# A change to a kernel

A Trainium2 kernel in Tile. Each change is traced through the code before it is run; then its result is given, and at the end why.

## The inputs

From the reference program:

~~~python
D_MODEL = 1024
BATCH = 1
SEQ = 256
DEPTH = 2
HEAD_DIM = 64
RWKV_HEADS = 8
RWKV_DIM = RWKV_HEADS * HEAD_DIM
DECAY_LORA = 64
ICLR_LORA = 64
GATE_LORA = 128
GA_Q_HEADS = 8
GA_KV_HEADS = 2
WA_Q_HEADS = 8
WA_KV_HEADS = 2
WINDOW = 128
BLOCK = 128
GRID_W = 64
ROPE_THETA = 10000.0
D_FF = 2816
N_BRANCH = 3
NORM_EPS = 1e-6
LNX_EPS = HEAD_DIM * 1e-5
NEG_INF = -1e30
RWKV_SPLITS = (RWKV_DIM, RWKV_DIM, RWKV_DIM, DECAY_LORA, DECAY_LORA, ICLR_LORA, ICLR_LORA, GATE_LORA)
RWKV_COLS = 3 * RWKV_DIM + 2 * DECAY_LORA + 2 * ICLR_LORA + GATE_LORA
GA_COLS = (GA_Q_HEADS + 2 * GA_KV_HEADS) * HEAD_DIM
WA_COLS = (WA_Q_HEADS + 2 * WA_KV_HEADS) * HEAD_DIM
GATE_COLS = N_BRANCH * D_MODEL
IN_COLS = RWKV_COLS + GA_COLS + WA_COLS + GATE_COLS
kernel_name = 'hybrid_rwkv7_axial_gqa_swa_macaron'
~~~

The reference program's inputs, by name, type and shape:

~~~text
x: float32 [1, 256, 1024]
ffn1_norm: float32 [2, 1024]
ffn1_w_up: float32 [2, 1024, 5632]
ffn1_w_down: float32 [2, 2816, 1024]
mix_norm: float32 [2, 1024]
w_in: float32 [2, 1024, 6528]
rwkv_mu: float32 [2, 1920]
rwkv_w0: float32 [2, 2, 512]
rwkv_w2: float32 [2, 2, 64, 512]
rwkv_a0: float32 [2, 2, 512]
rwkv_a2: float32 [2, 2, 64, 512]
rwkv_g2: float32 [2, 128, 512]
rwkv_k_k: float32 [2, 512]
rwkv_k_a: float32 [2, 512]
rwkv_r_k: float32 [2, 8, 64]
rwkv_lnx_g: float32 [2, 512]
rwkv_lnx_b: float32 [2, 512]
ga_q_norm: float32 [2, 64]
ga_k_norm: float32 [2, 64]
wa_sink: float32 [2, 8]
w_o_rwkv: float32 [2, 512, 1024]
w_o_ga: float32 [2, 512, 1024]
w_o_wa: float32 [2, 512, 1024]
w_out: float32 [2, 1024, 1024]
ffn2_norm: float32 [2, 1024]
ffn2_w_up: float32 [2, 1024, 5632]
ffn2_w_down: float32 [2, 2816, 1024]
final_norm: float32 [1024]
~~~

## The kernel

This version passes the check below. Parts that the changes do not touch are left out, as marked.

~~~python
from contextlib import ExitStack
import numpy as np
import concourse.bass as bass
import concourse.tile as tile
from concourse import mybir
F32 = mybir.dt.float32
F32R = mybir.dt.float32r
AF = mybir.ActivationFunctionType
ALU = mybir.AluOpType
AX = mybir.AxisListType
PSUM = bass.MemoryType.PSUM
D = 1024
S = 256
DFF = 2816
EPS = 1e-6
NRAW, NHI, NLO = 4, 4, 4
class Net:
    def __init__(self, ctx, tc, a, out):
        self.tc, self.nc, self.a, self.out = tc, tc.nc, a, out
        nc = tc.nc
        self.base = ctx.enter_context(tc.tile_pool(name="base", bufs=1))
        self.wp = ctx.enter_context(tc.tile_pool(name="wp", bufs=1))
        self.ps = ctx.enter_context(tc.tile_pool(name="ps", bufs=4, space=PSUM))
        b = self.base
        self.x = b.tile([128, 2, D], F32, name="x_res")
        self.hT = [b.tile([128, 8, S], F32R, name=f"hT{i}") for i in range(2)]
# ... lines 27 to 33 stand in the diff
            for j in range(2):
# ... lines 35 to 40 stand in the diff
        c = 0
        for s in srcs:
            shp = s.shape
            n = 1
            for d in shp[1:]:
                n *= d
            dst = raw[:, c:c + n]
            if len(shp) == 3:
                dst = dst.rearrange("p (k c) -> p k c", k=shp[1])
            nc.sync.dma_start(out=dst, in_=s)
            c += n
        hi = self.wp.tile([128, 1024], F32R, name="w_hi", tag="w_hi", bufs=NHI)
        lo = self.wp.tile([128, 1024], F32R, name="w_lo", tag="w_lo", bufs=NLO)
        nc.scalar.activation(hi[:, :c], raw[:, :c], AF.Copy)
# ... lines 55 to 61 stand in the diff
        mm(out, xh, wl, start=False, stop=False)
        mm(out, xl, wh, start=False, stop=stop)
    def acc(self, shape, name):
        return self.ps.tile(shape, F32, name=name, tag="acc", bufs=4)
    def bank(self, shape, name):
        return self.ps.tile(shape, F32, name=name, tag="aux", bufs=4)
    def split_T(self, src, n, dst, k0, ts, scale=1.0):
        nc = self.nc
        for j in range(0, n, 4):
# ... lines 71 to 77 stand in the diff
        nc = self.nc
        nc.scalar.activation(hi, pv, AF.Copy, scale=scale)
        if scale == 1.0:
            nc.vector.tensor_tensor(lo, pv, hi.bitcast(F32), ALU.subtract)
        else:
            nc.vector.scalar_tensor_tensor(lo, pv, scale, hi.bitcast(F32), ALU.mult, ALU.subtract)
    def gain(self, src, alloc):
        t = alloc()
        self.nc.sync.dma_start(out=t[:, 0:D], in_=src.unsqueeze(0).to_broadcast([128, D]))
        return t
    def normed(self, t, g):
        nc = self.nc
        h = g[:, D * (t + 1):D * (t + 2)]
        ss = self.wp.tile([128, 1], F32, name="ss", tag="ss", bufs=2)
        rs = self.wp.tile([128, 1], F32, name="rs", tag="rs", bufs=2)
        nc.scalar.activation(h, self.x[:, t, :], AF.Square, accum_out=ss)
        nc.gpsimd.tensor_scalar(ss, ss, 1.0 / D, EPS, ALU.mult, ALU.add)
# ... lines 95 to 97 left out
    def norm_T(self, t, g):
        self.split_T(self.normed(t, g), 8, self.hT, 0, slice(128 * t, 128 * t + 128))
    def store(self, t, g):
        self.nc.sync.dma_start(out=self.out[0, 128 * t:128 * t + 128, :], in_=self.normed(t, g))
    def follow(self, nxt, alloc):
        g = self.gain(nxt, alloc)
        last = len(nxt.shape) == 1 and nxt is self.a["final_norm"]
        return (lambda t: self.store(t, g)) if last else (lambda t: self.norm_T(t, g))
    def down(self, yT, w, nk, scale, then, tail=4):
        nc = self.nc
        acc = [[self.acc([128, 512], f"dn{t}{h}") for h in range(2)] for t in range(2)]
        held = []
        for k in range(nk):
            u = self.unit(w[128 * k:128 * k + 128, :])
            if k >= nk - tail:
                held.append((k, u))
                continue
            for t in range(2):
                for h in range(2):
                    self.mm3(acc[t][h], yT, k, slice(128 * t, 128 * t + 128), u, slice(512 * h, 512 * h + 512), k == 0, False)
        for t in range(2):
            for h in range(2):
                for k, u in held:
                    self.mm3(acc[t][h], yT, k, slice(128 * t, 128 * t + 128), u, slice(512 * h, 512 * h + 512), k == 0, k == nk - 1)
                xs = self.x[:, t, 512 * h:512 * h + 512]
                nc.vector.scalar_tensor_tensor(xs, acc[t][h], scale, xs, ALU.mult, ALU.add)
            then(t)
    def ffn(self, l, which, nxt, head=None, then=None):
        nc, a, tc = self.nc, self.a, self.tc
        wu, wd = a[f"{which}_w_up"][l], a[f"{which}_w_down"][l]
        with tc.tile_pool(name="ffn", bufs=1) as fp:
# ... lines 129 to 135 left out
            for g in range(6):
# ... lines 137 to 139 left out
                def one(kind, first):
                    res = [self.acc([128, 512], f"up{kind}{t}") for t in range(2)]
                    units = []
                    for kp in range(4):
                        rows = slice(256 * kp, 256 * kp + 256)
                        if kind < 2:
                            c0 = DFF * kind + 512 * g
                            u = self.unit(wu[rows, c0:c0 + 512].rearrange("(k p) c -> p k c", p=128))
                        else:
                            u = self.unit(*[wu[256 * kp + 128 * kk:256 * kp + 128 * kk + 128, :].rearrange("p (two c) -> p two c", two=2)[:, :, 2560:] for kk in range(2)])
                        units.append(u)
                        if not first:
                            for kk in range(2):
                                for t in range(2):
                                    k = 2 * kp + kk
                                    self.mm3(res[t], self.hT, k, slice(128 * t, 128 * t + 128), u, slice(512 * kk, 512 * kk + 512), k == 0, k == 7)
                    if first:
                        for t in range(2):
                            for k in range(8):
                                self.mm3(res[t], self.hT, k, slice(128 * t, 128 * t + 128), units[k // 2], slice(512 * (k % 2), 512 * (k % 2) + 512), k == 0, k == 7)
                    return res
                if g < 5:
                    gate = one(0, g == 0)
                    up = one(1, False)
                    gs, us = slice(0, 512), slice(0, 512)
                else:
                    gate = up = one(2, False)
                    gs, us = slice(0, 256), slice(256, 512)
                for t in range(2):
                    sg, av = sgv[0][(2 * g + t) % 3], sgv[1][(2 * g + t) % 3]
                    nc.scalar.activation(sg[:, :ng], gate[t][:, gs], AF.Silu)
# ... lines 171 to 176 stand in the diff
QKV0, GATE0 = 1920, 3456
def load_consts(n):
    nc, a, b = n.nc, n.a, n.base
    n.mask = b.tile([128, 128], F32, name="mask")
    n.eye2 = b.tile([128, 64], F32, name="eye2")
    n.bones = b.tile([128, 128], F32, name="bones")
    hl = b.tile([128, 4], F32, name="hsel")
    n.hsel, n.lane = hl[:, 0:2], hl[:, 2:4]
# ... lines 185 to 187 left out
class Mixer:
    def __init__(self, n, l, mp):
        self.n, self.l, self.mp, self.nc, self.a = n, l, mp, n.nc, n.a
        for x in ("w2", "a2", "g2", "par", "c1", "c2", "wa0h", "kah", "ka1"):
            setattr(self, x, getattr(n, x))
    def t(self, shape, name, tag=None, bufs=1, dt=F32):
        return self.mp.tile(shape, dt, name=name, tag=tag or name, bufs=bufs)
    @staticmethod
    def load_params(n, l):
        nc, a, b = n.nc, n.a, n.base
        if l == 0:
            n.w2, n.a2, n.g2 = (b.tile([128, 512], F32, name=x) for x in ("w2", "a2", "g2"))
            n.par = b.tile([128, R_N], F32, name="par")
# ... lines 201 to 203 left out
        prow = n.wp.tile([128, 1024], F32, name="prow", tag="w_raw", bufs=NRAW)[:R_N, :128]
        r = 0
        for nm, k in PARTS:
            src = a[nm][l]
            if len(src.shape) == 2:
                src = src.rearrange("h c -> (h c)")
            nc.scalar.dma_start(out=prow[r:r + k, :], in_=src.rearrange("(n p) -> n p", p=128))
            r += k
        nc.scalar.dma_start(out=n.w2, in_=a["rwkv_w2"][l].rearrange("d j c -> (d j) c"))
# ... lines 213 to 219 stand in the diff
        v(n.c1, par[:, 0:15], -1.0, 1.0, ALU.mult, ALU.add)
        v(n.c2, par[:, 0:15], 0.5, None, ALU.mult)
        v(n.wa0h, par[:, 15:31], 0.5, None, ALU.mult)
        v(n.kah, par[:, R_KA:R_KA + 4], 0.5, None, ALU.mult)
        v(n.ka1, par[:, R_KA:R_KA + 4], -0.5, 1.0, ALU.mult, ALU.add)
    def proj(self, c0, first=False, lo=None):
        n, w = self.n, self.a["w_in"][self.l]
        res = [n.acc([128, 512], f"pj{t}") for t in range(2)]
        units = []
        for kp in range(4):
            u = n.unit(w[256 * kp:256 * kp + 256, c0:c0 + 512].rearrange("(k p) c -> p k c", p=128), lo_engine=lo)
            units.append(u)
            if not first:
                for kk in range(2):
                    for t in range(2):
                        k = 2 * kp + kk
                        n.mm3(res[t], n.hT, k, slice(128 * t, 128 * t + 128), u, slice(512 * kk, 512 * kk + 512), k == 0, k == 7)
        if first:
            for t in range(2):
                for k in range(8):
                    n.mm3(res[t], n.hT, k, slice(128 * t, 128 * t + 128), units[k // 2], slice(512 * (k % 2), 512 * (k % 2) + 512), k == 0, k == 7)
        return res
    def qkv(self):
        nc = self.nc
        att = self.t([128, 16 * 256], "att", tag="Z")
        self.qk = att[:, 0:3072].rearrange("p (t c) -> p t c", t=2)
        split = self.t([128, 8 * 256], "qkT", tag="merged", dt=F32R)
        self.kT = split[:, 0:1024].rearrange("p (i k s) -> p i k s", i=2, k=2)
# ... lines 248 to 251 left out
        self.P = [at2[:, 1664 + 512 * i:2176 + 512 * i].rearrange("p (t s) -> p t s", t=2) for i in range(4)]
# ... lines 253 to 258 left out
        self.PT = [at3[:, 704 + 512 * i:1216 + 512 * i].rearrange("p (t s) -> p t s", t=2) for i in range(2)]
        self.sq = at3[:, 704:1344]
        self.rope.append(at3[:, 1728:1984].rearrange("p (i t c) -> p i t c", i=2, t=2))
# ... lines 262 to 277 left out
        for i in range(3):
            r = self.proj(QKV0 + 512 * i, first=(i == 0))
            for t in range(2):
                nc.scalar.activation(self.qk[:, t, 512 * i:512 * i + 512], r[t], AF.Copy)
    def attention(self, kind):
        nc, n = self.nc, self.n
        V = nc.vector
        o = 768 * kind
        qk = self.qk
        if kind == 0:
            ss = self.sm[:, 0:20].rearrange("p (t h) -> p t h", t=2)
            rs = self.sm[:, 20:40].rearrange("p (t h) -> p t h", t=2)
            for t in range(2):
                nc.scalar.activation(self.sq, qk[:, t, 0:640], AF.Square)
                V.tensor_reduce(ss[:, t], self.sq.rearrange("p (h c) -> p h c", c=64), AX.X, ALU.add)
            nc.gpsimd.tensor_scalar(self.sm[:, 0:20], self.sm[:, 0:20], 1.0 / 64, EPS, ALU.mult, ALU.add)
            nc.gpsimd.tensor_tensor(self.sm[:, 20:40], self.sm[:, 0:20], n.mhalf[:, 0:1].to_broadcast([128, 20]), ALU.pow)
        for t in range(2):
            x = qk[:, t, o:o + 640]
# ... lines 297 to 307 left out
            for h0, h1, C, Sn in secs:
                m = h1 - h0
                for r in range(nr):
                    for h in range(2):
                        dst = slice(32 * r + f * h, 32 * r + f * h + f)
                        src = slice(32 * r + f * (1 - h), 32 * r + f * (1 - h) + f)
                        V.tensor_tensor(t2h[:, h0:h1, dst], xh[:, h0:h1, src], Sn[:, dst].unsqueeze(1).to_broadcast([128, m, f]), ALU.mult)
            V.tensor_tensor(xh[:, 8:10, :], xh[:, 8:10, :], secs[-1][2].unsqueeze(1).to_broadcast([128, 2, 64]), ALU.mult)
            V.tensor_tensor(x[:, 512:640], x[:, 512:640], self.t2[:, 512:640], ALU.add)
            V.tensor_tensor(x[:, 0:512], t1, self.t2[:, 0:512], ALU.add)
            if kind == 0:
                V.tensor_tensor(xh, xh, rs[:, t].unsqueeze(2).to_broadcast([128, 10, 64]), ALU.mult)
# ... lines 320 to 326 stand in the diff
            nc.scalar.activation(self.kT[E[0], 0, kv, :], src, AF.Copy)
            nc.scalar.activation(self.kT[E[1], 0, kv, :], src, AF.Copy)
            for i in range(2):
                V.tensor_tensor(self.kT[E[i], 1, kv, :], src, self.kT[E[0], 0, kv, :].bitcast(F32), ALU.subtract)
        yT = [self.t([128, 4, S], f"yT{i}", tag=f"yT{i}", bufs=2, dt=F32R) for i in range(2)]
        self.yT[kind] = yT
        sm = self.sm
# ... lines 334 to 340 stand in the diff
                nc.scalar.activation(q[ep, e, :], p[ep, :256], AF.Copy)
                V.tensor_tensor(q[eo, e, :], p[ep, :256], q[ep, e, :].bitcast(F32), ALU.subtract)
        def soft(h):
            pr, e, kv = h // 2, h % 2, h // 4
            sc = n.bank([128, 2, 256], "sc")
# ... lines 346 to 352 stand in the diff
            c = 40 + 8 * (h % 4)
            mx, nm, den = sm[:, c:c + 2], sm[:, c + 2:c + 4], sm[:, c + 4:c + 6]
            V.tensor_reduce(mx, sc, AX.X, ALU.max)
            if kind == 1:
                V.scalar_tensor_tensor(nm, mx, 0.125, self.sink[:, h:h + 1].to_broadcast([128, 2]), ALU.mult, ALU.max)
# ... lines 358 to 360 left out
            P = self.P[h % 4]
            for t in range(2):
                nc.scalar.activation(P[:, t, :], sc[:, t, :], AF.Exp, scale=0.125, bias=nm[:, t:t + 1], accum_out=den[:, t:t + 1])
            if kind == 1:
                es = sm[:, c + 6:c + 8]
                nc.scalar.activation(es, nm, AF.Exp, bias=self.sink[:, h:h + 1])
                V.tensor_tensor(den, den, es, ALU.add)
            V.reciprocal(den, den)
            for t in range(2):
                V.tensor_scalar(P[:, t, :], P[:, t, :], den[:, t:t + 1], None, ALU.mult)
        def pv(pr):
            kv = pr // 2
            for e in range(2):
                P = self.P[(2 * pr + e) % 4]
# ... lines 375 to 386 stand in the diff
        soft(1)
        for pr in range(4):
            if pr < 3:
                qsplit(pr + 1)
                soft(2 * pr + 2)
                yield
                soft(2 * pr + 3)
            pv(pr)
            yield
    def rwkv_begin(self):
        nc, n, w = self.nc, self.n, self.a["w_in"][self.l]
        self.RKV = self.t([128, 3, 4, S], "RKV")
        self.LG = self.t([128, 3, S], "LG")
        scr = self.t([128, 520], "projpad", tag="gth", bufs=2)
        pad = [scr[:, 260 * i:260 * i + 258] for i in range(2)]
        scr2 = self.t([128, 512], "projsum", tag="kas", bufs=2)
# ... lines 403 to 407 left out
    def rwkv_proj(self, g):
        nc, n, w = self.nc, self.n, self.a["w_in"][self.l]
        if True:
            nch = 3 if g == 3 else 4
            wd = 128 * nch
            acc = [n.acc([128, 512], f"rk{j}") for j in range(nch)]
            units = []
            for kp in range(4):
                u = n.unit(w[256 * kp:256 * kp + 256, 512 * g:512 * g + wd].rearrange("(k p) c -> p k c", p=128))
                units.append(u)
            for kp in range(4):
                for j in range(nch):
# ... lines 420 to 426 stand in the diff
                        mm(o, wl, n.hT[0][:, k, :], start=False, stop=(k == 7))
            for j in range(nch):
                ch = 4 * g + j
                dst = self.LG[:, j, :] if g == 3 else self.RKV[:, g, j, :]
                i = self.npad = self.npad + 1
                p = self.pads[i % 2]
                nc.scalar.activation(p[:, 1:257], acc[j][:, :S], AF.Copy)
                nc.scalar.activation(dst, acc[j][:, :S], AF.Copy, scale=self.c1[:, ch:ch + 1])
                tt = self.shts[i % 2]
                nc.gpsimd.tensor_tensor(tt, p[:, 0:256], p[:, 2:258], ALU.add)
                nc.vector.scalar_tensor_tensor(dst, tt, self.c2[:, ch:ch + 1], dst, ALU.mult, ALU.add)
    def lora_act(self):
        nc = self.nc
        nc.scalar.activation(self.LG[:, 0, :], self.LG[:, 0, :], AF.Tanh)
        nc.scalar.activation(self.LG[:, 2, :], self.LG[:, 2, :], AF.Tanh, scale=0.5)
        nc.vector.tensor_scalar(self.LG[:, 2, :], self.LG[:, 2, :], 0.5, 0.5, ALU.mult, ALU.add)
    def head_rsqrt(self, sq, npair, mul, add, floor, nm):
        nc, n = self.nc, self.n
        sp = n.bank([128, 512], "hs")
# ... lines 446 to 452 stand in the diff
        rb = nm.rearrange("p (h c) -> p h c", c=64)
        nc.scalar.activation(rb, ss[:, :2 * W].unsqueeze(2).to_broadcast([128, 2 * W, 64]), AF.Copy)
        banks = []
        for p0 in range(0, npair, 2):
# ... lines 457 to 463 stand in the diff
        nc = self.nc
        self.kkh = self.t([128, 4, S], "kkh")
        scr = self.t([128, 2048], "kkscr", tag="bk8")
        sq = scr[:, 0:1024].rearrange("p (a s) -> p a s", a=4)
        for p in range(4):
            nc.scalar.activation(self.kkh[:, p, :], self.RKV[:, 1, p, :], AF.Copy, scale=self.par[:, R_KK + p:R_KK + p + 1])
        nc.scalar.activation(sq, self.kkh, AF.Square)
        banks = self.head_rsqrt(sq, 4, 1.0, 1e-24, True, scr[:, 1024:2048])
# ... lines 472 to 474 left out
    def prep(self, hf):
        nc, n = self.nc, self.n
        V = nc.vector
        ps = slice(2 * hf, 2 * hf + 2)
        r, k = (self.RKV[:, i, ps, :] for i in range(2))
        for d in range(2):
            def R(x):
                return (x if d == 0 else x[:, :, ::-1]).rearrange("p a (c t) -> p a c t", c=4)
            ds = slice(64 * d, 64 * d + 64)
            wp, ap = n.bank([128, 2, S], "lw"), n.bank([128, 2, S], "la")
            sw = self.t([128, 2, 4, 65], "sw")
            th = self.t([128, 2, S], "tha")
            nc.gpsimd.memset(sw[:, :, :, 0:1], 0.0)
# ... lines 488 to 495 stand in the diff
            V.tensor_scalar(sw[:, :, :, 1:65], sw[:, :, :, 1:65], 1.0, None, ALU.add)
            flat = sw.rearrange("p a c t -> p (a c t)")
            cs = flat
            V.tensor_tensor_scan(cs, n.scanm, flat, 0.0, ALU.mult, ALU.add)
            E1 = self.t([128, 2, 4, 65], "E1")
            Wi = self.t([128, 2, 4, 64], "Wi")
            nc.scalar.activation(E1.rearrange("p a c t -> p (a c t)"), cs, AF.Exp, scale=-0.5 * KAP)
            nc.scalar.activation(Wi, cs.rearrange("p (a c t) -> p a c t", a=2, c=4)[:, :, :, 1:65], AF.Exp, scale=0.5 * KAP)
            yield
            if d == 0:
                kk = self.kkh[:, ps, :]
                self.BK = self.t([128, 16, 2, 64], "BK", tag="bk8")
                self.ARV = self.t([128, 16, 3, 64], "ARV")
                self.kas = self.t([128, 2, S], "kas", bufs=2)
                self.Wc = self.t([128, 2, 2, 4], "Wc", bufs=2)
            nc.gpsimd.tensor_copy(self.Wc[:, d], E1[:, :, :, 64])
            gs = slice(8 * d, 8 * d + 8)
            g4 = lambda x: x.rearrange("p (a c) t -> p a c t", a=2)
            V.tensor_tensor(g4(self.ARV[:, gs, 0, :]), R(r), E1[:, :, :, 1:65], ALU.mult)
            for e in range(2):
                eh = slice(64 * e, 64 * e + 64)
                V.scalar_tensor_tensor(g4(self.ARV[eh, gs, 1 + e, :]), R(kk)[eh], -2.0, E1[eh, :, :, 0:64], ALU.mult, ALU.mult)
            kd = self.t([128, 2, S], "kd")
            for pp in range(2):
                p = 2 * hf + pp
                V.tensor_scalar(kd[:, pp, :], th[:, pp, :], self.kah[:, p:p + 1], self.ka1[:, p:p + 1], ALU.mult, ALU.add)
            if d == 0:
                nc.gpsimd.tensor_copy(self.kas, kd)
            else:
                nc.gpsimd.tensor_tensor(self.kas, self.kas, kd[:, :, ::-1], ALU.add)
            kd4 = kd.rearrange("p a (c t) -> p a c t", c=4)
            th4 = th.rearrange("p a (c t) -> p a c t", c=4)
            V.tensor_tensor(kd4, R(k), kd4, ALU.mult)
            V.scalar_tensor_tensor(th4, th4, 1.0, Wi, ALU.add, ALU.mult)
            for e in range(2):
                eh = slice(64 * e, 64 * e + 64)
                V.tensor_tensor(g4(self.BK[eh, gs, e, :]), R(kk)[eh], th4[eh], ALU.mult)
                nc.gpsimd.tensor_tensor(g4(self.BK[eh, gs, 1 - e, :]), kd4[eh], Wi[eh], ALU.mult)
            yield
    def prep_v(self, hf):
        nc = self.nc
        v = self.RKV[:, 2, 2 * hf:2 * hf + 2, :]
        for d in range(2):
            x = (v if d == 0 else v[:, :, ::-1]).rearrange("p a (c t) -> p a c t", c=4)
            gs = slice(8 * d, 8 * d + 8)
            for e in range(2):
                eh = slice(64 * e, 64 * e + 64)
# ... lines 543 to 549 stand in the diff
        Z = self.t([128, 2, 16, 128], "Zt", tag="Z")
        E = [slice(0, 64), slice(64, 128)]
        for q in range(4):
            for e in range(2):
                b = n.bank([128, 4, 128], "Lp")
                for c in range(4):
                    g = 4 * q + c
                    mm(b[:, c, :], BK[E[e], g].rearrange("p a t -> p (a t)"), ARV[E[e], g, 0:2 + e:1 + e, :], start=True, stop=True)
# ... lines 558 to 574 stand in the diff
        for e in range(2):
            for b in range(2):
                p0 = 64 * e + 32 * b
                V.transpose(sol[p0:p0 + 32], LA[p0:p0 + 32, e, :, 32 * b:32 * b + 32].rearrange("p g (u t) -> p t u g", u=2))
        Df = scr[:, 512:768]
        Dm = Df.rearrange("p (t s) -> p t s", t=16)
        V.scalar_tensor_tensor(Dm, sol[:, :, 0:16], n.lane[:, 0:1], sol[:, :, 16:32], ALU.mult, ALU.add)
        stmp = scr[:, 768:832]
        for s in range(1, 15):
            m = 15 - s
# ... lines 585 to 591 stand in the diff
        TD = blk(2).rearrange("p (g t) -> p g t", g=16)
        V.transpose(TD.rearrange("p g (u t) -> p t u g", u=2), sol)
        Tn = self.t([128, 16, 32], "Tn", tag="kd")
        V.transpose(Tn, TD)
        Q = [(e, b, slice(64 * e + 32 * b, 64 * e + 32 * b + 32)) for b in range(2) for e in range(2)]
        Gt = blk(0).rearrange("p (g t) -> p g t", g=16)
        gp = n.bank([128, 16, 32], "gp")
        for g in range(16):
# ... lines 600 to 605 stand in the diff
                mm(tp[p, g, :], Gt[p, g, :], TD[p, g, :], start=True, stop=True)
        T2 = blk(3).rearrange("p (g t) -> p g t", g=16)
        V.scalar_tensor_tensor(T2, TD, 2.0, tp, ALU.mult, ALU.add)
        Tn = self.t([128, 16, 32], "Tn", tag="kd")
        V.transpose(Tn, T2)
# ... lines 611 to 616 stand in the diff
            for e in range(2):
# ... lines 618 to 630 stand in the diff
                for e in range(2):
# ... lines 632 to 637 stand in the diff
                for e in range(2):
                    mm(b[E[e], c, :], TT[E[e], 4 * q + c, :], Z[E[e], e, 4 * q + c, :], start=True, stop=True)
# ... lines 640 to 645 stand in the diff
                for e in range(2):
                    mm(b[E[e], c, :], Z[E[e], e, 4 * q + c, 64:128], LR[E[e], e, 4 * q + c, :], start=True, stop=True)
# ... lines 648 to 654 stand in the diff
            for e in range(2):
                for q in range(4):
                    g = 4 * q + c
                    mm(b[E[e], q, :], LR[:, e, g, 64:128], Z[:, e, g, 0:64], start=True, stop=(c == 0))
                    if c:
                        mm(b[E[e], q, :], ARV[E[e], g, 1, :], Ss[c][E[e], q, :], start=False, stop=True)
# ... lines 661 to 666 stand in the diff
            for e in range(2):
                for c in range(4):
                    for pp in range(2):
                        q = 2 * d + pp
                        g = 4 * q + c
                        o = b[E[e], pp, c, :]
                        mm(o, Z[:, e, g, 0:64], LR[:, e, g, 0:64], start=True, stop=(c == 0))
# ... lines 674 to 697 stand in the diff
            V.tensor_scalar(y[:, pp, :], y[:, pp, :], self.par[:, R_LG + p:R_LG + p + 1], self.par[:, R_LB + p:R_LB + p + 1], ALU.mult, ALU.add)
            V.scalar_tensor_tensor(bon[:, pp, :], r[:, pp, :], self.par[:, R_RK + p:R_RK + p + 1], k[:, pp, :], ALU.mult, ALU.mult)
        nc.gpsimd.tensor_tensor(bon, bon, kas, ALU.mult)
        bb = n.bank([128, 2, S], "bonp")
        gb = n.bank([128, 2, S], "gatep")
        for pp in range(2):
# ... lines 704 to 741 stand in the diff
        self.rwkv_begin()
        A, B, P = self.attention(0), self.attention(1), self.prep(0)
        self.rwkv_proj(3)
        go(A)
        self.lora_act()
        go(P)
        go(A, 1)
        self.rwkv_proj(1)
        go(A, 2)
        self.kk_norm()
        self.rwkv_proj(0)
        go(A, 2)
        go(B)
        go(P, 2)
        go(A, 9)
        self.rwkv_proj(2)
        go(B, 3)
        go(P)
        go(B, 9)
        go(P, 9)
# ... lines 762 to 781 stand in the diff
def consts():
    c = {}
    f = np.float32
    c["c_ident"] = np.eye(128, dtype=f)
    s, t = np.meshgrid(np.arange(64), np.arange(64), indexing="ij")
# ... lines 787 to 793 left out
    sc = np.ones((8, 65), f)
    sc[:, 0] = 0.0
    c["c_scan"] = np.tile(sc.reshape(1, 520), (128, 1))
    tok = np.arange(S)
    def tab(pos, dim):
        inv = (f(10000.0) ** (-np.arange(0, dim, 2, dtype=f) / f(dim))).astype(f)
        ang = pos.astype(f)[:, None] * inv[None, :]
        cs, sn = np.cos(ang).astype(f), np.sin(ang).astype(f)
        return np.concatenate([cs, cs], 1), np.concatenate([-sn, sn], 1)
# ... lines 803 to 810 left out
def network(tc, a, out):
    with ExitStack() as ctx:
# ... lines 813 to 815 left out
        for l in range(2):
            n.ffn(l, "ffn1", a["mix_norm"][l], head=a["ffn1_norm"][0] if l == 0 else None, then=lambda: Mixer.load_params(n, l))
            with tc.tile_pool(name="mix", bufs=1) as mp:
                Mixer(n, l, mp).run(a["ffn2_norm"][l])
            n.ffn(l, "ffn2", a["ffn1_norm"][1] if l == 0 else a["final_norm"])
_INS = ["x", "ffn1_norm", "ffn1_w_up", "ffn1_w_down", "mix_norm", "w_in", "rwkv_mu", "rwkv_w0", "rwkv_w2",
        "rwkv_a0", "rwkv_a2", "rwkv_g2", "rwkv_k_k", "rwkv_k_a", "rwkv_r_k", "rwkv_lnx_g", "rwkv_lnx_b",
        "ga_q_norm", "ga_k_norm", "wa_sink", "w_o_rwkv", "w_o_ga", "w_o_wa", "w_out",
        "ffn2_norm", "ffn2_w_up", "ffn2_w_down", "final_norm"]
def kernel(**inputs):
    import concourse.bacc as bacc
    from concourse.bass_utils import run_bass_kernel_spmd
# ... lines 828 to 839 left out
~~~

## The check

Each version is built for the chip and then run in the instruction-level simulator with its race detector on. The run must end, and the outputs must be finite and agree with the reference within bounds. A version can fail by a data race, a semaphore race, a deadlock, NaN or inf, wrong values, a read of memory that it has not written, or a refusal by the build. The simulator fills memory that was never written with NaN and refuses most reads of bytes that still belong to an earlier tile. Tile gives a tile its slot at its first write; tiles of one tag take their slots in the order in which the code first writes them, while other ready work may be reordered; a deadlock over slots is found when the kernel is built.

## Change 1, to the kernel above

~~~diff
--- before.py
+++ after.py
@@ -27,7 +27,7 @@
         self.ident = b.tile([128, 128], F32, name="ident")
         self.mhalf = b.tile([128, 16], F32, name="mhalf")
         nc.gpsimd.memset(self.mhalf, -0.5)
-        self.first = True
+        self.pin = False
     def load_x(self):
         nc, a = self.nc, self.a
         for t in range(2):
@@ -35,6 +35,14 @@
                 nc.sync.dma_start(out=self.x[:, t, 512 * j:512 * j + 512],
                                   in_=a["x"][0, 128 * t:128 * t + 128, 512 * j:512 * j + 512])
         nc.sync.dma_start(out=self.ident, in_=a["c_ident"])
+    def mm(self, *a, **k):
+        return self.kept(self.nc.tensor.matmul(*a, **k))
+    def tr(self, *a, **k):
+        return self.kept(self.nc.tensor.transpose(*a, **k))
+    def kept(self, i):
+        if self.pin:
+            self.tc.keep_in_program_order(i)
+        return i
     def unit(self, *srcs, lo_engine=None):
         nc = self.nc
         raw = self.wp.tile([128, 1024], F32, name="w_raw", tag="w_raw", bufs=NRAW)
@@ -55,7 +63,7 @@
         (lo_engine or nc.vector).tensor_tensor(lo[:, :c], raw[:, :c], hi[:, :c].bitcast(F32), ALU.subtract)
         return hi, lo
     def mm3(self, out, xT, k, ts, wu, ws, start, stop):
-        mm = self.nc.tensor.matmul
+        mm = self.mm
         xh, xl = xT[0][:, k, ts], xT[1][:, k, ts]
         wh, wl = wu[0][:, ws], wu[1][:, ws]
         mm(out, xh, wh, start=start, stop=False)
@@ -71,7 +79,7 @@
             m = min(4, n - j)
             p = self.bank([128, 512], "tp")
             for i in range(m):
-                nc.tensor.transpose(p[:, 128 * i:128 * i + 128], src[:, 128 * (j + i):128 * (j + i) + 128], self.ident)
+                self.tr(p[:, 128 * i:128 * i + 128], src[:, 128 * (j + i):128 * (j + i) + 128], self.ident)
             pv = p[:, :128 * m].rearrange("p (k t) -> p k t", k=m)
             self.split(pv, dst[0][:, k0 + j:k0 + j + m, ts], dst[1][:, k0 + j:k0 + j + m, ts], scale)
     def split(self, pv, hi, lo, scale=1.0):
@@ -171,6 +179,9 @@
                     nc.vector.tensor_tensor(av[:, :ng], sg[:, :ng], up[t][:, us], ALU.mult)
                     self.split_T(av, ng // 128, aT, 4 * g, slice(128 * t, 128 * t + 128))
             self.down(aT, wd, 22, 0.5, self.follow(nxt, alloc))
+LOPAT = [0]
+CAP = 28
+FILL = {'L0': 0.5, 'L1': 0.5, 'T0': 0.5, 'T1': 0.5, 'inv0': 3, 'inv1': 3, 'g10': 1, 'g11': 1, 'g20': 1, 'g21': 1, 'g30': 0.5, 'g31': 0.5, 'tt0': 0.5, 'tt1': 0.5, 'lv0': 0.5, 'lv1': 0.5, 'tx0': 0.5, 'tx1': 0.5, 'rm0': 0.5, 'rm1': 0.5, 'st0': 0.5, 'st1': 0.5, 'pr0': 1, 'pv0': 1, 'p1_0': 1, 'p2_0': 1, 'p3_0': 1}
 KAP = float(np.exp(-0.5))
 R_MU, R_W0, R_A0, R_KK, R_KA, R_RK, R_LG, R_LB, R_N = 0, 15, 23, 31, 35, 39, 43, 47, 51
 PARTS = [("rwkv_mu", 15), ("rwkv_w0", 8), ("rwkv_a0", 8), ("rwkv_k_k", 4), ("rwkv_k_a", 4), ("rwkv_r_k", 4), ("rwkv_lnx_g", 4), ("rwkv_lnx_b", 4)]
@@ -213,7 +224,7 @@
         nc.scalar.dma_start(out=n.a2, in_=a["rwkv_a2"][l].rearrange("d j c -> (d j) c"))
         nc.scalar.dma_start(out=n.g2, in_=a["rwkv_g2"][l])
         pp = n.bank([128, 512], "parp")
-        nc.tensor.transpose(pp[:, :R_N], prow, n.ident[:R_N, :R_N])
+        n.tr(pp[:, :R_N], prow, n.ident[:R_N, :R_N])
         par = n.par
         nc.vector.tensor_copy(par, pp[:, :R_N])
         v = nc.gpsimd.tensor_scalar
@@ -320,7 +331,7 @@
         yield
         p = n.bank([128, 512], "kTp")
         for t in range(2):
-            nc.tensor.transpose(p[:, 128 * t:128 * t + 128], qk[:, t, o + 512:o + 640], n.ident)
+            n.tr(p[:, 128 * t:128 * t + 128], qk[:, t, o + 512:o + 640], n.ident)
         for kv in range(2):
             E = [slice(64 * kv, 64 * kv + 64), slice(64 - 64 * kv, 128 - 64 * kv)]
             src = p[E[0], :256]
@@ -334,7 +345,7 @@
         def qsplit(pr):
             p = n.bank([128, 512], "qTp")
             for t in range(2):
-                nc.tensor.transpose(p[:, 128 * t:128 * t + 128], qk[:, t, o + 128 * pr:o + 128 * pr + 128], n.ident)
+                n.tr(p[:, 128 * t:128 * t + 128], qk[:, t, o + 128 * pr:o + 128 * pr + 128], n.ident)
             q = self.qT[pr % 2]
             for e in range(2):
                 ep, eo = slice(64 * e, 64 * e + 64), slice(64 - 64 * e, 128 - 64 * e)
@@ -346,7 +357,7 @@
             q = self.qT[pr % 2]
             for t in range(2):
                 for i in range(2):
-                    nc.tensor.matmul(sc[:, t, :], q[:, e, 128 * t:128 * t + 128], self.kT[:, i, kv, :], start=(i == 0), stop=(i == 1))
+                    n.mm(sc[:, t, :], q[:, e, 128 * t:128 * t + 128], self.kT[:, i, kv, :], start=(i == 0), stop=(i == 1))
             if kind == 1:
                 mid = sc.rearrange("p t s -> p (t s)")[:, 128:384]
                 V.tensor_tensor(mid, mid, self.wam, ALU.add)
@@ -375,12 +386,12 @@
                 pt = n.bank([128, 2, 256], "ptp")
                 for t in range(2):
                     for kt in range(2):
-                        nc.tensor.transpose(pt[:, kt, 128 * t:128 * t + 128], P[:, t, 128 * kt:128 * kt + 128], n.ident)
+                        n.tr(pt[:, kt, 128 * t:128 * t + 128], P[:, t, 128 * kt:128 * kt + 128], n.ident)
                 nc.scalar.activation(self.PT[e], pt, AF.Copy)
             yp = n.bank([128, 512], "yp")
             for kt in range(2):
                 for e in range(2):
-                    nc.tensor.matmul(yp[64 * e:64 * e + 64, :256], qk[:, kt, o + 640 + 64 * kv:o + 704 + 64 * kv], self.PT[e][:, kt, :], start=(kt == 0), stop=(kt == 1))
+                    n.mm(yp[64 * e:64 * e + 64, :256], qk[:, kt, o + 640 + 64 * kv:o + 704 + 64 * kv], self.PT[e][:, kt, :], start=(kt == 0), stop=(kt == 1))
             n.split(yp[:, :256], yT[0][:, pr, :], yT[1][:, pr, :])
         qsplit(0)
         soft(0)
@@ -420,7 +431,7 @@
                     for kk in range(2):
                         k = 2 * kp + kk
                         wh, wl = (x[:, wd * kk + 128 * j:wd * kk + 128 * j + 128] for x in units[kp])
-                        mm = nc.tensor.matmul
+                        mm = n.mm
                         o = acc[j][:, :S]
                         mm(o, wh, n.hT[0][:, k, :], start=(k == 0), stop=False)
                         mm(o, wh, n.hT[1][:, k, :], start=False, stop=False)
@@ -446,7 +457,7 @@
         W = 2 * npair
         for t in range(2):
             for p in range(npair):
-                nc.tensor.matmul(sp[:, W * t + 2 * p:W * t + 2 * p + 2], sq[:, p, 128 * t:128 * t + 128], n.hsel, start=True, stop=True)
+                n.mm(sp[:, W * t + 2 * p:W * t + 2 * p + 2], sq[:, p, 128 * t:128 * t + 128], n.hsel, start=True, stop=True)
         ss = self.t([128, 16], "hss", bufs=2)
         nc.vector.tensor_scalar(ss[:, :2 * W], sp[:, :2 * W], mul, add, ALU.mult, ALU.max if floor else ALU.add)
         nc.gpsimd.tensor_tensor(ss[:, :2 * W], ss[:, :2 * W], n.mhalf[:, :2 * W], ALU.pow)
@@ -457,7 +468,7 @@
             b = n.bank([128, 2, S], "hb")
             for p in range(2):
                 for t in range(2):
-                    nc.tensor.transpose(b[:, p, 128 * t:128 * t + 128], rb[:, W * t + 2 * (p0 + p):W * t + 2 * (p0 + p) + 2, :].rearrange("p e c -> p (e c)"), n.ident)
+                    n.tr(b[:, p, 128 * t:128 * t + 128], rb[:, W * t + 2 * (p0 + p):W * t + 2 * (p0 + p) + 2, :].rearrange("p e c -> p (e c)"), n.ident)
             banks.append(b)
         return banks
     def kk_norm(self):
@@ -488,8 +499,8 @@
             for pp in range(2):
                 p = 2 * hf + pp
                 cs = slice(128 * p, 128 * p + 128)
-                nc.tensor.matmul(wp[:, pp, :], self.w2[ds, cs], self.LG[ds, 0, :], start=True, stop=True)
-                nc.tensor.matmul(ap[:, pp, :], self.a2[ds, cs], self.LG[ds, 1, :], start=True, stop=True)
+                n.mm(wp[:, pp, :], self.w2[ds, cs], self.LG[ds, 0, :], start=True, stop=True)
+                n.mm(ap[:, pp, :], self.a2[ds, cs], self.LG[ds, 1, :], start=True, stop=True)
                 rv = (lambda x: x) if d == 0 else (lambda x: x[:, ::-1])
                 nc.scalar.activation(sw[:, pp, :, 1:65], rv(wp[:, pp, :]).rearrange("p (c t) -> p c t", c=4), AF.Tanh, scale=0.5, bias=self.wa0h[:, 4 * d + p:4 * d + p + 1])
                 nc.scalar.activation(th[:, pp, :], rv(ap[:, pp, :]), AF.Tanh, scale=0.5, bias=self.wa0h[:, 8 + 4 * d + p:8 + 4 * d + p + 1])
@@ -543,7 +554,7 @@
                 nc.scalar.activation(self.ARV[eh, gs, 2 - e, :].rearrange("p (a c) t -> p a c t", a=2), x[eh], AF.Copy)
     def wkv(self, hf):
         nc, n = self.nc, self.n
-        V, mm = nc.vector, nc.tensor.matmul
+        V, mm = nc.vector, n.mm
         BK, ARV = self.BK, self.ARV
         LA = self.t([128, 2, 16, 64], "LAt", tag="LA")
         LR = self.t([128, 2, 16, 128], "LRt", tag="LR")
@@ -558,17 +569,18 @@
                 gs = slice(4 * q, 4 * q + 4)
                 V.tensor_tensor(LA[:, e, gs, :], b[:, :, 64:128], n.mask[:, 64:128].unsqueeze(1).to_broadcast([128, 4, 64]), ALU.mult)
                 V.tensor_tensor(LR[:, e, gs, 0:64], b[:, :, 0:64], n.mask[:, 0:64].unsqueeze(1).to_broadcast([128, 4, 64]), ALU.mult)
+            yield "L"
         for e in range(2):
             for i in range(2):
                 gs = slice(8 * i, 8 * i + 8)
                 b1, b2 = n.bank([128, 8, 64], "T1"), n.bank([128, 8, 64], "T2")
                 for g in range(8):
                     idn = n.ident[E[e], E[e]]
-                    nc.tensor.transpose(b1[:, g, :], BK[E[e], 8 * i + g].rearrange("p a t -> p (a t)"), idn)
-                    nc.tensor.transpose(b2[:, g, :], ARV[E[e], 8 * i + g, 1:3, :].rearrange("p a t -> p (a t)"), idn)
+                    n.tr(b1[:, g, :], BK[E[e], 8 * i + g].rearrange("p a t -> p (a t)"), idn)
+                    n.tr(b2[:, g, :], ARV[E[e], 8 * i + g, 1:3, :].rearrange("p a t -> p (a t)"), idn)
                 nc.scalar.activation(LR[:, e, gs, 64:128], b1, AF.Copy)
                 nc.scalar.activation(Z[:, e, gs, 0:64], b2, AF.Copy)
-        yield
+            yield "T"
         scr = self.t([128, 2048], "sol", tag="bk8")
         blk = lambda i: scr[:, 512 * i:512 * i + 512]
         sol = blk(0).rearrange("p (t s) -> p t s", t=16)
@@ -585,7 +597,7 @@
             tv = stmp[:, :m * s].rearrange("p (t c) -> p t c", t=m)
             V.tensor_tensor(tv, Dm[:, s + 1:16, s:s + 1].to_broadcast([128, m, s]), Dm[:, s:s + 1, 0:s].to_broadcast([128, m, s]), ALU.mult)
             V.tensor_tensor(Dm[:, s + 1:16, 0:s], Dm[:, s + 1:16, 0:s], tv, ALU.add)
-        yield
+        yield "inv"
         V.memset(Df[:, 0:256:17], 1.0)
         V.tensor_scalar(sol[:, :, 0:16], Dm, n.lane[:, 0:1], None, ALU.mult)
         V.tensor_scalar(sol[:, :, 16:32], Dm, n.lane[:, 1:2], None, ALU.mult)
@@ -600,6 +612,7 @@
             for e, b, p in Q:
                 mm(gp[p, g, :], LA[p, e, g, 32 * b:32 * b + 32], Tn[p, g, :], start=True, stop=True)
         V.tensor_tensor(Gt, gp, Tn, ALU.subtract)
+        yield "g1"
         tp = n.bank([128, 16, 32], "tp1")
         for g in range(16):
             for e, b, p in Q:
@@ -611,6 +624,7 @@
         TT = self.TT
         for e, b, p in Q:
             nc.scalar.activation(TT[p, :, 32 * b:32 * b + 32], T2[p], AF.Copy)
+        yield "g2"
         Gt = Tn
         gp = n.bank([128, 16, 32], "gp")
         for g in range(16):
@@ -618,13 +632,14 @@
                 mm(gp[64 * e + 32:64 * e + 64, g, :], LA[64 * e:64 * e + 32, e, g, 32:64], Tn[64 * e:64 * e + 32, g, :], start=True, stop=True)
         for e in range(2):
             nc.scalar.activation(Gt[64 * e + 32:64 * e + 64], gp[64 * e + 32:64 * e + 64], AF.Copy)
+        yield "g3"
         tp = n.bank([128, 16, 32], "tp2")
         for g in range(16):
             for e in range(2):
                 mm(tp[64 * e:64 * e + 32, g, :], Gt[64 * e + 32:64 * e + 64, g, :], T2[64 * e + 32:64 * e + 64, g, :], start=True, stop=True)
         for e in range(2):
             V.tensor_copy(TT[64 * e:64 * e + 32, :, 32:64], tp[64 * e:64 * e + 32])
-        yield
+        yield "tt"
         for i in range(2):
             b = n.bank([128, 8, 64], "lv")
             for g in range(8):
@@ -632,6 +647,7 @@
                     mm(b[E[e], g, :], LA[E[1 - e], e, 8 * i + g, :], Z[E[1 - e], e, 8 * i + g, 0:64], start=True, stop=True)
             for e in range(2):
                 (V.tensor_copy if e else nc.scalar.copy)(Z[E[e], e, 8 * i:8 * i + 8, 64:128], b[E[e]])
+        yield "lv"
         for q in range(4):
             b = n.bank([128, 4, 128], "tx")
             for c in range(4):
@@ -640,6 +656,7 @@
             for e in range(2):
                 dst = Z[E[e], e, 4 * q:4 * q + 4, :].rearrange("p c (h t) -> p c h t", h=2)[:, :, ::-1, :]
                 (V.tensor_copy if e else nc.scalar.copy)(dst, b[E[e]].rearrange("p c (h t) -> p c h t", h=2))
+            yield "tx"
         for q in range(4):
             b = n.bank([128, 4, 128], "rm")
             for c in range(4):
@@ -648,7 +665,7 @@
             gs = slice(4 * q, 4 * q + 4)
             V.tensor_tensor(ARV[:, gs, 0, :], ARV[:, gs, 0, :], b[:, :, 0:64], ALU.add)
             V.tensor_tensor(ARV[:, gs, 1, :], b[:, :, 64:128], n.eye2.unsqueeze(1).to_broadcast([128, 4, 64]), ALU.add)
-        yield
+            yield "rm"
         Ss = [None]
         for c in range(3):
             b = n.bank([128, 4, 64], "st")
@@ -661,6 +678,7 @@
             s = LA[:, 0, 4 * c:4 * c + 4, :]
             V.tensor_tensor(s, b[:, :, :], self.Wc.rearrange("p d a c -> p (d a) c")[:, :, c:c + 1].to_broadcast([128, 4, 64]), ALU.mult)
             Ss.append(s)
+            yield "st"
         yb = []
         for d in range(2):
             b = n.bank([128, 2, 4, 64], "y")
@@ -674,24 +692,27 @@
                         if c:
                             mm(o, Ss[c][E[e], q, :], ARV[E[e], g, 0, :], start=False, stop=True)
             yb.append(b.rearrange("p a c t -> p a (c t)"))
+            yield "y"
         self.pz = self.t([128, 4, 512], "pz", tag="Z")
         y = self.pz[:, 0].rearrange("p (a s) -> p a s", a=2)
         nc.scalar.activation(y, yb[1][:, :, ::-1], AF.Copy)
         V.tensor_tensor(y, y, yb[0], ALU.add)
         self.y = y
         yield
-    def post(self, hf, y, kas, yT):
+    def post(self, hf, y, kas, yT, fill):
         nc, n = self.nc, self.n
-        V, mm = nc.vector, nc.tensor.matmul
+        V, mm = nc.vector, n.mm
         ps = slice(2 * hf, 2 * hf + 2)
         r, k, v = (self.RKV[:, i, ps, :] for i in range(3))
         b = n.bank([128, 2, S], "mean")
         for pp in range(2):
             mm(b[:, pp, :], n.bones, y[:, pp, :], start=True, stop=True)
+        fill("p1")
         V.tensor_tensor(y, y, b, ALU.subtract)
         sq, bon = (self.pz[:, i].rearrange("p (a s) -> p a s", a=2) for i in (1, 2))
         nc.scalar.activation(sq, y, AF.Square)
         rb = self.head_rsqrt(sq, 2, 1.0 / 64, 64 * 1e-5, False, self.pz[:, 3])[0]
+        fill("p2")
         V.tensor_tensor(y, y, rb, ALU.mult)
         for pp in range(2):
             p = 2 * hf + pp
@@ -704,38 +725,56 @@
             p = 2 * hf + pp
             mm(bb[:, pp, :], n.bones, bon[:, pp, :], start=True, stop=True)
             mm(gb[:, pp, :], self.g2[:, 128 * p:128 * p + 128], self.LG[:, 2, :], start=True, stop=True)
+        fill("p3")
         V.scalar_tensor_tensor(bon, bb, 64.0, v, ALU.mult, ALU.mult)
         V.tensor_tensor(y, y, bon, ALU.add)
         V.tensor_tensor(y, y, gb, ALU.mult)
         n.split(y, yT[0][:, ps, :], yT[1][:, ps, :])
-    def branch(self, j, yT, wo, last=False):
+    def branch(self, j, yT, wo):
         nc, n = self.nc, self.n
-        w = self.a[wo][self.l]
+        w, wi = self.a[wo][self.l], self.a["w_in"][self.l]
         for h in range(2):
-            gt = self.proj(GATE0 + 1024 * j + 512 * h, lo=nc.gpsimd)
-            th = []
-            for t in range(2):
-                x = self.t([128, 520], "gth", bufs=2)[:, :512]
-                nc.scalar.activation(x, gt[t], AF.Tanh, scale=0.5)
-                th.append(x)
+            c0 = GATE0 + 1024 * j + 512 * h
+            gt = [n.acc([128, 512], f"gt{t}") for t in range(2)]
+            for kp in range(4):
+                u = n.unit(wi[256 * kp:256 * kp + 256, c0:c0 + 512].rearrange("(k p) c -> p k c", p=128), lo_engine=self.lo())
+                for kk in range(2):
+                    k = 2 * kp + kk
+                    for t in range(2):
+                        n.mm3(gt[t], n.hT, k, slice(128 * t, 128 * t + 128), u, slice(512 * kk, 512 * kk + 512), k == 0, k == 7)
+                if kp == 3:
+                    th = []
+                    for t in range(2):
+                        x = self.t([128, 520], "gth", bufs=2)[:, :512]
+                        nc.scalar.activation(x, gt[t], AF.Tanh, scale=0.5)
+                        th.append(x)
+                yield
             cs = slice(512 * h, 512 * h + 512)
-            units = [n.unit(w[256 * kp:256 * kp + 256, cs].rearrange("(k p) c -> p k c", p=128), lo_engine=nc.gpsimd) for kp in range(2)]
-            for t in range(2):
-                r = n.acc([128, 512], "wo")
-                for k in range(4):
-                    n.mm3(r, yT, k, slice(128 * t, 128 * t + 128), units[k // 2], slice(512 * (k % 2), 512 * (k % 2) + 512), k == 0, k == 3)
-                m = self.merged[:, t, cs]
-                if j == 1:
-                    nc.vector.scalar_tensor_tensor(m, th[t], 1.0, r, ALU.add, ALU.mult)
-                else:
-                    nc.vector.scalar_tensor_tensor(th[t], th[t], 1.0, r, ALU.add, ALU.mult)
-                    nc.gpsimd.tensor_tensor(m, m, th[t], ALU.add)
+            r = [n.acc([128, 512], f"wo{t}") for t in range(2)]
+            for kp in range(2):
+                u = n.unit(w[256 * kp:256 * kp + 256, cs].rearrange("(k p) c -> p k c", p=128), lo_engine=self.lo())
+                for t in range(2):
+                    for kk in range(2):
+                        k = 2 * kp + kk
+                        n.mm3(r[t], yT(), k, slice(128 * t, 128 * t + 128), u, slice(512 * kk, 512 * kk + 512), k == 0, k == 3)
+                    if kp == 1:
+                        m = self.merged[:, t, cs]
+                        if j == 1:
+                            nc.vector.scalar_tensor_tensor(m, th[t], 1.0, r[t], ALU.add, ALU.mult)
+                        else:
+                            nc.vector.scalar_tensor_tensor(th[t], th[t], 1.0, r[t], ALU.add, ALU.mult)
+                            nc.gpsimd.tensor_tensor(m, m, th[t], ALU.add)
+                yield
+    def lo(self):
+        self.nlo += 1
+        return self.nc.vector if LOPAT[self.nlo % len(LOPAT)] else self.nc.gpsimd
     def run(self, nxt):
         n, nc = self.n, self.nc
         self.yT = {}
         def go(g, k=1):
             for _ in range(k):
                 next(g, None)
+        n.pin = True
         self.qkv()
         self.TT = self.t([128, 16, 64], "TT")
         nc.gpsimd.memset(self.TT, 0.0)
@@ -762,20 +801,38 @@
         self.prep_v(0)
         self.merged = self.t([128, 2, D], "merged")
         ya = [self.t([128, 4, S], f"yT{i}", tag=f"yT{i}", bufs=2, dt=F32R) for i in range(2)]
-        W, P = self.wkv(0), self.prep(1)
-        go(W, 2)
-        go(P)
-        go(W, 9)
-        y0, kas0 = self.y, self.kas
-        go(P, 9)
-        self.prep_v(1)
-        self.post(0, y0, kas0, ya)
-        go(self.wkv(1), 9)
-        self.post(1, self.y, self.kas, ya)
         yb, yc = self.yT[0], self.yT[1]
-        self.branch(1, yb, "w_o_ga")
-        self.branch(2, yc, "w_o_wa")
-        self.branch(0, ya, "w_o_rwkv")
+        self.nlo = 0
+        def fillers():
+            for j, yT, wo in ((1, lambda: yb, "w_o_ga"), (2, lambda: yc, "w_o_wa"), (0, lambda: ya, "w_o_rwkv")):
+                yield from self.branch(j, yT, wo)
+        F = fillers()
+        state = [0.0, 0]
+        def fill(step, cap=CAP):
+            state[0] += FILL.get(step, 0.0)
+            while state[0] >= 1.0:
+                state[0] -= 1.0
+                if state[1] < cap:
+                    state[1] += 1
+                    next(F, None)
+        for hf in range(2):
+            W = self.wkv(hf)
+            if hf == 0:
+                P = self.prep(1)
+            for step in W:
+                if step == "inv" and hf == 0:
+                    go(P)
+                fill(f"{step}{hf}")
+            y, kas = self.y, self.kas
+            if hf == 0:
+                for _ in P:
+                    fill("pr0")
+                self.prep_v(1)
+                fill("pv0")
+            self.post(hf, y, kas, ya, lambda k: fill(f"{k}_{hf}"))
+        for _ in F:
+            pass
+        n.pin = False
         for t in range(2):
             n.split_T(self.merged[:, t, :], 8, n.hT, 0, slice(128 * t, 128 * t + 128), 0.5)
         n.down(n.hT, self.a["w_out"][self.l], 8, 1.0, n.follow(nxt, lambda: self.t([128, 3 * D], "gh", tag="Z")))
~~~

### Trace

1. Hunks in order.
- `Net.__init__`: `self.first` becomes `self.pin = False`. New `mm`, `tr` and `kept` wrap matmul and transpose and call `tc.keep_in_program_order(i)` while pinned.
- `mm3`, `split_T`, `load_params`, attention, `rwkv_proj`, `head_rsqrt`, `prep`: the same operands go through the wrappers.
- New globals `LOPAT`, `CAP`, `FILL`.
- `wkv`: labelled yields, more of them. `post`: a `fill` callback at three points.
- `branch`: becomes a generator; touches tags `acc`, `gth`, `w_raw`, `w_hi`, `w_lo`, and tile `merged`.
- `run`: pins PE, interleaves filler calls with `wkv`, `prep(1)`, `post`; touches tag `yT{i}` (bufs=2) through `ya`.

2. Names. `n.mm` and `n.tr` belong to Net, and Mixer reaches them through `n`. In `wkv` and `post`, `mm = n.mm` is a bound method taking the same arguments. `self.nlo = 0` stands before `F` is first advanced. `LOPAT[...]` is 0, so `lo()` always gives `nc.gpsimd`, an SBUF-only subtract of `raw` and `hi`, with no PSUM operand. The printed lines do not show whether anything else reads `first`; nothing printed does. How `keep_in_program_order` works inside is not shown; its name and use fix PE to code order.

3. Pinning makes PE run in code order between `n.pin = True` and `n.pin = False`. Question: does some tile need a slot whose previous holder is read only later in code? Such a place could live with reordering but can deadlock with a pinned PE. Tag by tag follows.

4. `yT{i}`, bufs=2: attention 0 writes the first (`yb`), attention 1 the second (`yc`), and `ya` is the third. `ya` is first written by `n.split(y, yT[0][:, ps, :], ...)` at the end of `post(0)`, so `yb` must be finished. Its readers are the `wo` matmuls of branch 1. In the old code those came after `post(0)`, and only reordering let them go first. In the new code the number of filler calls before that split decides.

5. Filler steps: each `h` yields 4 times for `kp` in the gate and 2 for `wo`, so 6; a branch has 12 and three have 36. Call 1 runs gate kp=0; calls 5 and 6 read `yb` for h=0; calls 11 and 12 read it for h=1. It is enough that the twelfth comes before the split.

6. Calls for hf=0, accumulated: `L0` 4 yields × 0.5 = 2; `T0` 2 × 0.5 gives 3; `inv0` 3 gives 6; `g10` 7; `g20` 8; `g30` 8.5; `tt0` 9; `lv0` 9.5; `tx0` 4 × 0.5 gives 11.5; `rm0` 13.5; `st0` 3 × 0.5 gives 15. `y0` and the bare last yield (`"None0"`) are not in `FILL` and add 0. `prep(1)` has 4 yields, one consumed at `inv`, so three `pr0` give 18; `pv0` 19; `p1_0` 20; `p2_0` 21; `p3_0` 22. The split follows call 22, so call 12 is ten calls earlier in PE order. `yb` has its last reader ahead of the first `ya` write, and the slot question closes.

7. Does any filler read `ya` before `post(1)` has written its second half? Branch 0 starts at call 25; its gate takes calls 25 to 28 and its first `yT()` read is call 29. For hf=1: `L1` gives 24, `T1` 25, `inv1` 28. `if state[1] < cap` with 28 stops there. `post(1)` then writes `ya[..., 2:4, :]`, and `for _ in F` runs 29 to 36. So the read falls one call past the cap, never inside it.

8. `acc`, 4 banks: call 1 takes two for `gt`, which the Tanh at kp=3 frees; call 5 takes two for `r`, freed by the vector ops of call 6. No more than four are live, and the next pair waits only on earlier code. Groups in `gt[0]` and `gt[1]` lie in separate banks, so a start flag in one does not touch the other, nor the `aux` groups between them; the Trainium skill's PSUM page limits the clear to one bank. `start` is at k=0, `stop` at k=7 or k=3, each reached once.

9. `aux`, 4 banks: fillers call `n.acc` only. `post` holds `mean` over `fill("p1")`, the `hb` bank over `p2`, and `bb` and `gb` over `p3`; `wkv` holds two `y` banks over an unfilled step. None is needed by a filler.

10. `gth`, bufs=2: the earlier user is `projpad`, last used in `rwkv_proj(2)`, before the fillers. The two `th` tiles appear at call 4 and are last read at call 6; the next pair comes at call 10. At the cap, the pair written at call 28 stays until 29 and 30, with no other `gth` write between.

11. Weight tags, 4 slots: each filler step makes one unit and consumes it in the same step. `first=True` in `qkv` and `rwkv_proj` hold exactly 4 before a matmul, and 4 slots exist.

12. `merged` shares a tag with `qkT`. It is first written at call 6. Attention has 8 printed yields, and A gets 15 advances, B 13, so both are done earlier unless the left-out lines yield many more times. Call 6 writes `merged` through j==1; call 18 (branch 2) adds to it, and branch 0 later; both `h` halves get their j==1 write first.

13. `bk8`, `kd`, `Z`, `kas`, `Wc`. `sol` replaces `BK` after the T transposes. At `inv`, `go(P)` runs only up to the first yield, before `BK`, `ARV`, `kas`, `kd` are allocated, as `go(W, 2); go(P)` did. The rest of `P` comes after `wkv(0)` ends, so both `Tn` tiles in tag `kd` and the `Wc` reads are over. `y, kas = self.y, self.kas` is taken before `for _ in P` rebinds `self.kas`. `wkv(1)` reads `self.BK` at its first advance, after `P`. `pz` of hf=0 is used up by the split before `Zt` of hf=1 is written, and step 6 shows the split is not held.

14. Early phase under pinning: `kkscr` precedes `BK`; B's first advance stops before `kTp`, and B's `kT` writes come after `go(A, 9)`. `sw`, `tha`, `E1`, `Wi` are reused only after the step that read them. No slot there waits on later code.

15. Weighing. The riskiest access is the first `ya` write against `yb`'s slot with PE pinned; it closes by 22 calls against the 12 needed. Next is branch 0 reading `ya`, closed by `CAP = 28`. No growth in SBUF or PSUM and no new operand kind appears. What stays open is only the unseen behaviour of `keep_in_program_order`. The forecast is a pass.

Verdict before the run: it passes the check (chance of passing: 85 in 100).

### Result

The version passed the check.

## Why change 1 passed

A near version read memory that it had not written, or went out of bounds:

~~~text
RuntimeError: Attempt to read data for sbuf tensor yT0_2944 (id: 361) accessed memory that's potentially conflicting with
  - yT0_1975 (line 205, 
~~~

From that version to this one:

~~~diff
--- before.py
+++ after.py
@@ -181,5 +181,5 @@
             self.down(aT, wd, 22, 0.5, self.follow(nxt, alloc))
 LOPAT = [0]
-CAP = 32
+CAP = 28
 FILL = {'L0': 0.5, 'L1': 0.5, 'T0': 0.5, 'T1': 0.5, 'inv0': 3, 'inv1': 3, 'g10': 1, 'g11': 1, 'g20': 1, 'g21': 1, 'g30': 0.5, 'g31': 0.5, 'tt0': 0.5, 'tt1': 0.5, 'lv0': 0.5, 'lv1': 0.5, 'tx0': 0.5, 'tx1': 0.5, 'rm0': 0.5, 'rm1': 0.5, 'st0': 0.5, 'st1': 0.5, 'pr0': 1, 'pv0': 1, 'p1_0': 1, 'p2_0': 1, 'p3_0': 1}
 KAP = float(np.exp(-0.5))
@@ -830,5 +830,4 @@
                 self.prep_v(1)
                 fill("pv0")
-            print("POST", hf, state)
             self.post(hf, y, kas, ya, lambda k: fill(f"{k}_{hf}"))
         for _ in F:
~~~

The place that could most easily break is branch 0, whose `wo` matmuls read `ya`. `post(1)` writes planes 2 and 3 of `ya` through `n.split(y, yT[0][:, ps, :], ...)`. Each branch takes 12 filler calls, so branch 0 starts at call 25. Call 29 reads k = 0, 1, which `post(0)` wrote; call 30 reads k = 2, 3.

The first half makes 22 calls: 15 in `wkv`, 3 `pr0`, 1 `pv0`, 3 in `post`. In the second, `L1` gives 24, `T1` 25, `inv1` 28. Then `if state[1] < cap` with `CAP = 28` stops the fillers, and the remaining calls run in `for _ in F`, after `post(1)`.

With `CAP = 32`, `g11` makes call 29 and `g21` call 30, before `post(1)` in code order. Tile takes dependences in that order, so no write precedes the read. `yT0` has `bufs=2` and `ya` is its third tile, so its unwritten planes still hold an earlier tile's bytes. The message names two `yT0` tiles; that they are `ya` and the first attention's is likely. The deciding rule comes from the code and the message: write in code order before the read. The deleted `print` has no effect.

On a chip. No chip run of this version is shown, and a pass in the simulator leaves that open.

The trace in hindsight. Step 7 decided it: it found branch 0's gate at calls 25 to 28, the `yT()` reads after that, and the cap of 28. It stopped short in one respect: call 29 reads planes that `post(0)` had written, so the first harmful read is call 30, two past the cap. That margin is not run.

Step 10 is false in "stays until 29 and 30": `th` is read only under `if kp == 1`, so at call 30 alone; the slot conclusion stands.

Recounts of steps 6 and 12 hold: 15 + 3 + 1 + 3 = 22 calls; A gets 15 advances, B 13, over 8 printed yields. Step 12 rests partly on left-out lines; steps 2 and 15 leave `keep_in_program_order` unseen. The pass settles both for this build.

To carry over. When generator steps are interleaved by a budget, count which call first reads each plane of a shared tile, and check that the cap stops before that call until the code that writes the plane has been traced.
